# A change to a kernel

A Trainium2 kernel in Tile. Each change is traced through the code before it is run; then its result is given, and at the end why.

## The inputs

From the reference program:

~~~python
D_MODEL = 2048
BATCH = 1
SEQ = 256
DEPTH = 1
RET_HEADS = 4
RET_HEAD_DIM = 256
RET_WIDTH = RET_HEADS * RET_HEAD_DIM
RET_CHUNK = 128
RET_ROPE_THETA = 10000.0
MOBA_HEADS = 8
MOBA_HEAD_DIM = 128
MOBA_WIDTH = MOBA_HEADS * MOBA_HEAD_DIM
MOBA_BLOCK = 256
MOBA_TOPK = 3
MOBA_Q_CHUNK = 64
ROPE_THETA = 500000.0
ROT_DIM = MOBA_HEAD_DIM // 4
D_FF = 5632
CONV_WIDTH = 3
EPS = 1e-6
IN_SIZES = (RET_WIDTH, RET_WIDTH, RET_WIDTH, RET_WIDTH,
            MOBA_WIDTH, MOBA_WIDTH, MOBA_WIDTH,
            D_MODEL, D_MODEL)
IN_TOTAL = sum(IN_SIZES)
kernel_name = "hybrid_retention_moba_convffn"
_drawn_inputs = setup_inputs
def setup_inputs(seed: int = 0) -> dict:
    key = jax.random.key(seed)
    ks = jax.random.split(key, 14)
    f32 = jnp.float32
    def normal(k, shape, scale):
        return jax.random.normal(k, shape, f32) * scale
    def gain(k, shape):
        return 1.0 + 0.05 * jax.random.normal(k, shape, f32)
    return {
        "x": jax.random.normal(ks[0], (BATCH, SEQ, D_MODEL), f32),
        "attn_norm_w": gain(ks[1], (DEPTH, D_MODEL)),
        "w_in": normal(ks[2], (DEPTH, D_MODEL, IN_TOTAL), D_MODEL ** -0.5),
        "ret_norm_w": gain(ks[3], (DEPTH, RET_WIDTH)),
        "w_ret_up": normal(ks[4], (DEPTH, RET_WIDTH, D_MODEL), RET_WIDTH ** -0.5),
        "w_moba_up": normal(ks[5], (DEPTH, MOBA_WIDTH, D_MODEL), MOBA_WIDTH ** -0.5),
        "w_out": normal(ks[6], (DEPTH, D_MODEL, D_MODEL), D_MODEL ** -0.5),
        "ffn_norm_w": gain(ks[7], (DEPTH, D_MODEL)),
        "w_ffn_up": normal(ks[8], (DEPTH, D_MODEL, 2 * D_FF), D_MODEL ** -0.5),
        "conv_w": normal(ks[9], (DEPTH, CONV_WIDTH, 2 * D_FF), CONV_WIDTH ** -0.5),
        "conv_b": normal(ks[10], (DEPTH, 2 * D_FF), 0.01),
        "w_ffn_down": normal(ks[11], (DEPTH, D_FF, D_MODEL), D_FF ** -0.5),
        "final_norm_w": gain(ks[12], (D_MODEL,)),
    }
def setup_inputs(seed=0):
    import zlib
    import numpy as np
    out = dict(_drawn_inputs(seed))
    spreads = {}
    factors = {'ret_norm_w': 3.491, 'conv_b': 8.0}
    for name, (base, spread) in spreads.items():
        noise = np.random.default_rng([zlib.crc32(name.encode()), seed]).standard_normal(out[name].shape)
        drawn = base * np.exp(spread * noise) if base else spread * noise
        out[name] = __import__('jax').numpy.asarray(drawn.astype(out[name].dtype))
    for name, factor in factors.items():
        out[name] = (out[name] * factor).astype(out[name].dtype)
    return out
~~~

## The kernel

This version passes the check below. Parts that the changes do not touch are left out, as marked.

~~~python
import functools
from contextlib import ExitStack
import numpy as np
import concourse.bass as bass
import concourse.tile as tile
from concourse import mybir
from concourse._compat import with_exitstack
F32 = mybir.dt.float32
F32R = mybir.dt.float32r
AF = mybir.ActivationFunctionType
OP = mybir.AluOpType
AX = mybir.AxisListType
PSUM = bass.MemoryType.PSUM
P = 128
S = 256
NT = S // P
D = 2048
KD = D // P
RH, RD = 4, 256
MH, MD = 8, 128
DFF = 5632
NFB = DFF // P
CW = 512
EPS = 1e-6
MASKED = -1e30
V_ATTN, V_RET, V_FFN, V_CONV = 0, 16, 24, 40
NVEC = V_CONV + 4 * 2 * NFB
RAW_BUFS, PART_BUFS = 5, 4
def pieces_in():
    rw, mw = RH * RD, MH * MD
    rq, rk, rv, rg = 0, rw, 2 * rw, 3 * rw
    mq = 4 * rw
    mk, mv = mq + mw, mq + 2 * mw
    gr = mq + 3 * mw
    gm = gr + D
    out = []
    for hg in range(2):
        for hp in range(2):
            h = 4 * hg + 2 * hp
            out.append(("mqk", h, [(b + MD * x, MD) for x in (h, h + 1) for b in (mk, mq)]))
            if hp == 0:
                out.append(("mv", hg, [(mv + CW * hg, CW)]))
    for hg in range(2):
        vg = [("rv", hg, [(rv + CW * hg, CW)]), ("rg", hg, [(rg + CW * hg, CW)])]
        qk = [("rqk", h, [(rk + RD * h, RD), (rq + RD * h, RD)]) for h in (2 * hg, 2 * hg + 1)]
        out += qk + vg if hg else vg + qk
    gates = [(("gr", c, [(gr + CW * c, CW)]), ("gm", c, [(gm + CW * c, CW)])) for c in range(D // CW)]
    return out, gates
def plan():
    first, gates = pieces_in()
    groups = [(k, n, "w_in", cols, D) for k, n, cols in first]
    for c in range(D // CW):
        for k, n, cols in gates[c]:
            groups.append((k, n, "w_in", cols, D))
        groups.append(("um", c, "w_moba_up", [(CW * c, CW)], MH * MD))
        groups.append(("ur", c, "w_ret_up", [(CW * c, CW)], RH * RD))
    for c in range(D // CW):
        groups.append(("wo", c, "w_out", [(CW * c, CW)], D))
    for f in range(0, NFB, 2):
        cols = [(b + P * x, P) for x in (f, f + 1) for b in (0, DFF)]
        groups.append(("up", f, "w_ffn_up", cols, D))
    for c in range(D // CW):
        groups.append(("dn", c, "w_ffn_down", [(CW * c, CW)], DFF))
    return groups
SEVEN = ((3, 4, 6, 7, 8, 10, 11, 12, 14, 15, 16, 18, 19), (1, 2, 3, 4, 6, 7, 8, 10, 11, 12, 14, 15, 16))
SEVEN_K = ((0, 1, 2, 3, 4, 5, 6, 7, 8, 9, 10, 11, 12), (4, 5, 8, 9, 11, 12, 10, 0, 1, 2, 3, 6, 7))
IN_PLACE = (3, 6, 10, 14, 18, 23, 32, 36)
SUMS_IN_UP = (6, 10, 12, 14, 18, 20, 22, 24, 28, 32, 36, 38, 40)
SUMS_FROM = {1: (1, "xb2"), 2: (2, "xb1"), 3: (3, "xb1"), 4: (4, "q1"), 5: (5, "q1"), 6: (6, "ua"), 8: (7, "wa"),
             10: (8, "xb1"), 11: (9, "xb1"), 12: (10, "xb2"), 13: (11, "ua"), 15: (12, "wa"), 27: (0, "q1"), 28: (1, "q1"),
             30: (2, "ua"), 31: (3, "wa"), 33: (6, "xb2"), 35: (7, "ua")}
RELOADS, WEIGHTS_AT = (13, 16, 34, 36), 15
PAD = 8
SEVEN_GATES, SEVEN_OUT = ((4, 5, 6),) + ((0, 1, 3, 4, 6),) * 2 + ((0, 1, 2, 4, 5, 6),), ((3, 4, 5), (1, 2, 4))
GATES_AT, SUMS_AT_ONCE = 56, (4, 12, 15, 18, 24, 27, 30, 36, 40, 51, 57, 60)
SUMS_IN_GATES = (0, 9, 33)
MADE_NEAR = {25: (19, 21)}
PREPARED_AT = (5, 19, 23, 27, 31, 33, 35, 38, 40, 43, 46, 51)
PREPARED_IN = "p01p01p01p10"
def paired(first, where, n):
    rest = list(range(len(where), n))
    out = []
    for i in range(n):
        k = where.index(i) if i in where else rest.pop(0)
        out.append((i in where, [(g, k) for g in first]))
    return out
def middle():
    out = []
    for c in range(D // CW):
        out += paired([("gr", c), ("gm", c)], SEVEN_GATES[c], KD // 2)
        for g in (("um", c), ("ur", c)):
            out += [(False, [(g, k), (g, k + 1)]) for k in (0, 2)]
    for p in range(2):
        out += paired([("wo", 2 * p), ("wo", 2 * p + 1)], SEVEN_OUT[p], KD // 2)
    return out
def down():
    out = []
    for p, where in enumerate(SEVEN):
        c = 2 * p
        rest = list(range(len(where), NFB // 4 * 2))
        for i in range(NFB // 2):
            if p == 1 and i == NFB // 2 - 4:
                for d in (c, c + 1):
                    out += [(False, [(rest[j], d), (rest[j + 1], d)]) for j in (0, 2)]
                break
            k = SEVEN_K[p][where.index(i)] if i in where else rest.pop(0)
            out.append((i in where, [(k, c), (k, c + 1)]))
    return out
@with_exitstack
def block(ctx: ExitStack, tc: tile.TileContext, a):
    nc = tc.nc
    groups = plan()
    sb = ctx.enter_context(tc.tile_pool(name="sb", bufs=1))
    rp = ctx.enter_context(tc.tile_pool(name="rp", bufs=1, side="right"))
    wp = ctx.enter_context(tc.tile_pool(name="wp", bufs=1))
    wq = ctx.enter_context(tc.tile_pool(name="wq", bufs=1))
    ps = ctx.enter_context(tc.tile_pool(name="ps", bufs=1, space=PSUM))
    banks = ExitStack()
    spare = {"att": banks.enter_context(tc.tile_pool(name="psa", bufs=1, space=PSUM))}
    px = ctx.enter_context(tc.tile_pool(name="px", bufs=1))
    left, right = ExitStack(), ExitStack()
    dr = ctx.enter_context(tc.tile_pool(name="dr", bufs=1, space=bass.MemoryType.DRAM))
    above = ExitStack()
    ctx.enter_context(tc.manual_schedule())
    def pool(stack, name, side="left"):
        return stack.enter_context(tc.tile_pool(name=name, bufs=1, side=side))
    rt = pool(above, "rt", "right")
    def f32(ap):
        return ap.bitcast(F32)
    raws, parts = {}, {}
    wts = a["wts"]
    n_halves = wts.shape[0]
    at_half, order = {}, []
    for kind, n, _, _, rows in groups:
        at_half[kind, n] = sum(r for *_, r in groups[:len(at_half)]) // 256
    for kind, n, _, _, rows in groups:
        if kind == "gr" and n == 0:
            order += [at_half[g] + k for _, two in middle() for g, k in two]
        if kind == "up" or len(order) < at_half["gr", 0]:
            order += range(at_half[kind, n], at_half[kind, n] + rows // 256)
    order += [at_half["dn", c] + k for _, two in down() for k, c in two]
    down_at = n_halves // 2 - NFB
    ready = [GATES_AT + i for i, (seven, two) in enumerate(middle())
             if seven and i not in SUMS_AT_ONCE and i not in MADE_NEAR]
    near = {2 * (GATES_AT + i): i for i in MADE_NEAR}
    assert len(ready) == len(PREPARED_AT)
    ready += [down_at + i for i, (seven, _) in enumerate(down()) if seven and i not in IN_PLACE]
    ready = {2 * i: j for j, i in enumerate(ready)}
    in_gates = sorted(list(near) + [n for n, j in ready.items() if j < len(PREPARED_AT)])
    first_out = in_gates.index(min(n for n in in_gates if n >= 2 * (GATES_AT + 48)))
    differences = dr.tile([len(ready), P, 4 * CW], F32, name="differences")
    sums_kept = dr.tile([len(SUMS_IN_UP), P, 2 * CW], F32, name="sums_kept")
    def flat(tile):
        return tile.rearrange("p a b -> p (a b)")
    def make_ready(j, b, waits):
        n = next(n for n, i in ready.items() if i == j)
        def fetch():
            for h in range(2):
                nc.sync.dma_start(flat(b[:, 2 * h:2 * h + 2, :]), wts[order[n + h]])
        steps = [
            fetch,
            lambda: nc.vector.tensor_sub(b[:, 1:4:2, :], twice(b[:, 3, :]), b[:, 1:3, :]),
            lambda: nc.vector.tensor_sub(b[:, 2, :], b[:, 2, :], b[:, 1, :]),
            lambda: nc.vector.tensor_sub(b[:, 0, :], b[:, 0, :], b[:, 2, :]),
            lambda: nc.sync.dma_start(differences[j], flat(b))]
        for step, wait in zip(steps, waits + (0,)):
            step()
            for _ in range(wait):
                yield
    def spans(n):
        step = CW if n < 1 else 2 * CW
        return [slice(c, c + step) for c in range(0, 2 * CW, step)]
    def load(n, *some):
        if n < n_halves:
            if n not in raws:
                raws[n] = rp.tile([P, 2 * CW], F32, name="raw", bufs=RAW_BUFS)
            if n - 1 in ready:
                nc.sync.dma_start(raws[n][:, :CW], wts[order[n], :, :CW])
                nc.sync.dma_start(raws[n][:, CW:], differences[ready[n - 1], :, 3 * CW:])
                return
            for w in some or spans(n):
                nc.sync.dma_start(raws[n][:, w], wts[order[n], :, w])
    got = []
    def get_gate(u):
        if u < len(in_gates):
            if u == 0:
                got.extend(two_of(rt.tile([P, 2, 3, CW], F32, name="got", tag="p", bufs=1)))
            if in_gates[u] not in near:
                nc.sync.dma_start(flat(got[u % 2]), differences[ready[in_gates[u]], :, :3 * CW])
    def make_near(n, step):
        full, b22 = got[in_gates.index(n) % 2], big["tt"][in_gates.index(n) % 2]
        if step == 0:
            nc.sync.dma_start(flat(full[:, 0:2, :]), wts[order[n]])
            nc.sync.dma_start(full[:, 2, :], wts[order[n + 1], :, :CW])
            nc.sync.dma_start(b22, wts[order[n + 1], :, CW:])
        else:
            nc.vector.tensor_sub(full[:, 1, :], b22, full[:, 1, :])
            nc.vector.tensor_sub(full[:, 2, :], full[:, 2, :], full[:, 1, :])
            nc.vector.tensor_sub(full[:, 0, :], full[:, 0, :], full[:, 2, :])
    def split_gate(n, th, tl):
        u = in_gates.index(n)
        full = got[u % 2]
        if isinstance(th, list):
            for i in range(3):
                split2(th[i], tl[i], full[:, i, :])
        else:
            split2(th, tl, full)
        if u + 2 != first_out + 1:
            get_gate(u + 2)
    def part(n, *some):
        if n < n_halves:
            if n not in parts:
                parts[n] = [wp.tile([P, 2 * CW], F32R, name=x, bufs=PART_BUFS) for x in ("whi", "wlo")]
            for w in some or spans(n):
                split2(parts[n][0][:, w], parts[n][1][:, w], raws[n][:, w])
            if not some or some[0] == spans(n)[-1]:
                raws.pop(n)
                load(n + RAW_BUFS)
    def split2(hi, lo, full, scale=None):
        if scale is None:
            nc.scalar.activation(hi, full, AF.Copy)
            nc.vector.tensor_sub(lo, full, f32(hi))
        else:
            nc.scalar.activation(hi, full, AF.Copy, scale=scale)
            nc.vector.scalar_tensor_tensor(lo, full, scale, f32(hi), op0=OP.mult, op1=OP.subtract)
    stream, between = [], []
    def mm(out, a, b, to=between, **kw):
        to.append(lambda: nc.tensor.matmul(out, a, b, **kw))
    def mm3(out, ah, al, bh, bl, start, stop, **kw):
        mm(out, ah, bh, start=start, stop=False, **kw)
        mm(out, ah, bl, start=False, stop=False, **kw)
        mm(out, al, bh, start=False, stop=stop, **kw)
    def all3(products):
        for bank, edges, ah, al, bh, bl in products:
            for x in (ah, al):
                begin, end = edges(1)
                mm(bank, x, bh, start=begin, stop=end, to=stream)
        for bank, edges, ah, al, bh, bl in products:
            begin, end = edges(1)
            mm(bank, ah, bl, start=begin, stop=end, to=stream)
    def flip(out, full):
        between.append(lambda: nc.tensor.transpose(out, full, ident))
    def issue():
        middle = len(stream) // 2
        for one_mm in stream[:middle] + between + stream[middle:]:
            one_mm()
        stream.clear()
        between.clear()
    def att(name):
        return spare["att"].tile([P, 512], F32, name=name, tag="att", bufs=4)
    def first_pair():
        return ps.tile([P, 2, 512], F32, name="acc", bufs=2)
    def second_pair():
        if "up" not in spare:
            banks.close()
            spare.pop("att")
            spare["up"] = banks.enter_context(tc.tile_pool(name="psu", bufs=1, space=PSUM))
        return spare["up"].tile([P, 2, 512], F32, name="acc2", bufs=2)
    def pair(ap):
        return ap.rearrange("p (a t) -> p a t", a=2)
    def twice(ap):
        return ap[:, None, :].to_broadcast([ap.shape[0], 2, ap.shape[1]])
    def rsqrt(name, ss, n):
        nt = ss.shape[1]
        ms = sb.tile([P, nt], F32, name=name + "ms", bufs=2)
        nc.vector.tensor_scalar(ms, ss, 1.0 / n, EPS, op0=OP.mult, op1=OP.add)
        r = sb.tile([P, nt], F32, name=name, bufs=2)
        nc.gpsimd.tensor_tensor(r, ms, mhalf[:, :nt], op=OP.pow)
        return r
    def across(r):
        t = att("across")
        for j in range(NT):
            mm(t[:, j * P:(j + 1) * P], r[:, j:j + 1].to_broadcast([P, P]), ident, start=True, stop=True)
        return t[:, :S]
    tasks = []
    def spawn(task, *args, after=0):
        def stages():
            for _ in range(after):
                yield
            rest = task(*args)
            if rest is not None:
                yield from rest
        tasks.append(stages())
    def run_tasks():
        for g in list(tasks):
            try:
                next(g)
            except StopIteration:
                tasks.remove(g)
    sb.tile([P, PAD], F32, name="pad")
    vec = sb.tile([P, NVEC], F32, name="vec")
    ident = sb.tile([P, P], F32, name="ident")
    early = sb.tile([P, 1], F32, name="early")
    nc.gpsimd.memset(early, 1.0)
    mhalf = sb.tile([P, NT], F32, name="mhalf")
    nc.gpsimd.memset(mhalf, -0.5)
    xtiles = []
    for i, n in enumerate((4, 4, 2, 6)):
        x = px.tile([P, n, 2, S], F32R, name=f"xb{i}", bufs=1)
# ... lines 300 to 302 left out
    ot = {k: px.tile([P, 8, S], F32R, name="ot" + k) for k in ("rh", "rl", "mh", "ml")}
# ... lines 304 to 310 left out
    def load_x(k, n=4):
        if k % 8 == 0:
            x = big["xt"][k // 8] = wq.tile([P, 2, D // 2], F32, name="xt", tag=f"q{k // 8}", bufs=1)
            for i in range(2):
                xts[k // 4 + i] = x[:, i, :].rearrange("p (k t) -> p k t", t=S)
        nc.sync.dma_start(xts[k // 4][:, k % 4:k % 4 + n, :], a["xT"][:, k:k + n, :])
    def part_x(k):
        for j in range(k, min(k + 2, KD)):
            split2(xh[j], xl[j], xts[j // 4][:, j % 4, :], vec[:, V_ATTN + j:V_ATTN + j + 1])
            if k == 0:
                part(0, spans(0)[j])
    def setup():
        cst = {}
        def fetch(*names):
            for name in names:
                p = a[name].shape[0]
                cst[name] = p0.tile([p, a[name].shape[1]], F32, name=name)
                nc.sync.dma_start(cst[name], a[name])
        for _ in range(3):
            yield
        sums = p0.tile([P, NT, 2], F32, name="sums")
        rows = []
        def fetch_rows():
            i = len(rows)
            rows.append(big["xt"][i // 2][:, i % 2, :])
            nc.sync.dma_start(rows[i], xrows[:, i // 2, (i % 2) * D // 2:(i % 2 + 1) * D // 2])
        def square(i):
            nc.scalar.activation(rows[i], rows[i], AF.Square, accum_out=sums[:, i // 2, i % 2:i % 2 + 1])
# ... lines 339 to 351 left out
        k1["mask"] = p1.tile([P, P], F32, name="maskf")
# ... lines 353 to 355 left out
        ss = p0.tile([P, NT], F32, name="ss")
# ... lines 357 to 361 left out
        for name, p in (("rcos", P), ("mcos", P), ("msin", 32)):
            k1[name] = p1.tile([p, S], F32, name=name + "r")
            nc.vector.tensor_mul(k1[name], cst[name], b[:p])
        k1["rsin"] = p1.tile([P, 2, S], F32, name="rsinr")
# ... lines 366 to 368 left out
        k1["decay"] = p1.tile([P, RH, S], F32, name="decay")
        nc.sync.dma_start(k1["decay"], a["decay"])
        nc.sync.dma_start(vec[:, V_RET:], a["vec"][:, V_RET:])
    def keep_v(fulls, vh, vl):
        for t, full in enumerate(fulls):
            split2(vh[:, t], vl[:, t], full.rearrange("p (h d) -> p h d", h=vh.shape[2]), k1["r1"][:, t:t + 1])
    swap16 = [(i + 16) % 32 for i in range(32)]
    def summed(acc, name):
        full = p1.tile([P, 2, S], F32, name=name, tag="full", bufs=2)
        nc.scalar.activation(full, acc[:, :, S:], AF.Copy)
        nc.vector.tensor_add(full, acc[:, :, :S], full)
        return full
    def moba(full, h):
        sw = p1.tile([32, 2, S], F32, name="sw", tag="tmp", bufs=2)
# ... lines 383 to 387 left out
        both = p1.tile([P, 2, 2, S], F32R, name="mkq", tag="kq", bufs=4)
# ... lines 389 to 395 left out
        st = p1.tile([P, 3, 2], F32, name="st", bufs=2)
        pe = p1.tile([P, 384], F32, name="pe", bufs=2)
# ... lines 398 to 407 left out
        ri = p1.tile([P, 2], F32, name="ri", bufs=2)
# ... lines 409 to 417 left out
        th = p1.tile([P, 384], F32R, name="th", bufs=2)
        tl = p1.tile([P, 384], F32R, name="tl", bufs=2)
# ... lines 420 to 428 left out
    def retention(fulls, h):
        hv = slice((h % 2) * RD, (h % 2 + 1) * RD)
        hs, ls = [], []
        for full in fulls:
            b = p1.tile([P, 2, S], F32, name="rb", tag="tmp", bufs=2)
# ... lines 434 to 438 left out
        for full in fulls:
            both = p1.tile([P, 2, 2, S], F32R, name="rkq", tag="kq", bufs=4)
# ... lines 441 to 451 left out
        full = p1.tile([P, 384], F32, name="sd", tag="pe", bufs=2)
        nc.vector.tensor_mul(full[:, :S], s[:, :S], k1["decay"][:, h, :])
        rest = p1.tile([P, 2, P], F32, name="rest", bufs=1)
# ... lines 455 to 457 left out
        th = p1.tile([P, 384], F32R, name="rth", tag="th", bufs=2)
        tl = p1.tile([P, 384], F32R, name="rtl", tag="tl", bufs=2)
# ... lines 460 to 469 left out
        ss = p1.tile([P, NT], F32, name="rss", bufs=2)
        on = p1.tile([P, NT, RD], F32, name="on", **({"tag": "full", "bufs": 2} if h == 3 else {"bufs": 1}))
# ... lines 472 to 493 left out
    def renew_x():
        x = px.tile([P, 6, 2, S], F32R, name="xb3", bufs=1)
        for j in range(3):
            xtiles[5 + j] = x[:, 2 * j:2 * j + 2]
        for k in range(10, KD):
            xb[k] = xtiles[k // 2][:, k % 2]
            xh[k], xl[k] = xb[k][:, 0, :], xb[k][:, 1, :]
    def flips(full, two, c, gates):
# ... lines 502 to 507 left out
        for b in range(2):
            k = 4 * c + 2 * b
            if gates:
                if len(big["mh"]) == c:
                    for x, tag in zip("hl", (("mgh2", "mgl2"), ("room", "g4"))[c - 2]):
                        big["m" + x].append(big["pm"].tile([P, 4, S], F32R, name=f"mg{x}{c}", tag=tag, bufs=1))
# ... lines 514 to 518 left out
    def x2_half(pool_x, tag):
        return pool_x.tile([P, NT, 2 * CW], F32, name="x2", tag=tag, bufs=1)
    def x2_of(c, n=1):
        return big["x2"][c // 2][:, :, c % 2 * CW:(c % 2 + n) * CW]
    def squares(c):
        x2 = x2_of(c)
        for t in range(NT):
            nc.scalar.activation(big["junk"], x2[:, t, :], AF.Square, accum_out=big["ss2"][:, t, c:c + 1])
    def second_norm():
        ss = sb.tile([P, NT], F32, name="ss2t")
        nc.vector.reduce_sum(ss, big["ss2"], axis=AX.X)
        r = rsqrt("r2", ss, D)
        yield
        b = across(r)
        yield
        big["r2b"] = sb.tile([P, S], F32, name="r2b")
        nc.vector.tensor_copy(big["r2b"], b)
    def ffn_slot(f):
        if f < 8:
            return ot["rh"][:, f, :], ot["rl"][:, f, :]
        if f < 16:
            return ot["mh"][:, f - 8, :], ot["ml"][:, f - 8, :]
        return big["gh"][:, f - 16, :], big["gl"][:, f - 16, :]
# ... lines 542 to 561 left out
    def finish(acc, t, more):
        c, half = D // CW - 1, CW // 2
        x3, v3 = [x[:, t, :] for x in big["x2"]], slice(CW, 2 * CW)
        ms = sb.tile([P, 3], F32, name="r3ms", bufs=2)
        r = sb.tile([P, 1], F32, name="r3", bufs=2)
# ... lines 567 to 588 left out
        for h, b, e in ((0, 3, 4), (1, 0, 2), (1, 2, 3), (1, 3, 4)):
            v = x3[h][:, b * half:e * half]
            if (h, b) == (1, 3):
                nc.vector.scalar_tensor_tensor(v, v, r, wf[:, half:], op0=OP.mult, op1=OP.mult)
            elif t == 0 and (h, b) == (1, 0):
                nc.scalar.activation(v, v, AF.Copy, scale=r)
            else:
# ... lines 596 to 598 left out
    def by_k(*tiles):
        return [[x[:, k, :] for k in range(x.shape[1])] for x in tiles]
    def opened(kind, n):
        if kind in ("mv", "rv"):
            if kind == "mv":
                now[kind, n] = [ot["m" + x][:, 4 * n:4 * n + 4, :].rearrange("p h (t d) -> p t h d", t=NT) for x in "hl"]
            else:
                now[kind, n] = [ot["r" + x][:, 4 * n:4 * n + 4, :].rearrange("p (h t) d -> p t h d", t=NT) for x in "hl"]
        elif kind == "rg":
            now[kind, n] = p1.tile([P, NT, CW], F32, name="gate", bufs=1)
        if kind == "rv" and n == 1:
            right.close()
            big["pg"] = pool(right, "pg", "right")
        return xh, xl
    def gated(c):
        return [big[pg].tile([P, NT, CW], F32, name=name, bufs=1) for pg, name in (
            ("pg" if c % 2 == 0 else "pg2", f"sr{c % 2}"), ("pg", "sm"))]
    def middle_pool():
        assert not tasks, len(tasks)
        left.close()
        pm = big["pm"] = pool(left, "pm")
        big["pg2"] = pool(right, "pg2", "right")
        for x in "hl":
            big["m" + x] = [pm.tile([P, 4, S], F32R, name=f"mg{x}{c}") for c in range(2)]
        big["room"] = two_of(pm.tile([P, 2, CW], F32, name="room"))
        big["tt"] = two_of(pm.tile([P, 2, CW], F32, name="tt"))
        big["th"], big["tl"] = (pm.tile([P, 3, CW], F32R, name="t" + x) for x in "hl")
    def closed(kind, n, acc, more):
        if kind in ("mv", "rv"):
            if kind == "mv":
                both = p1.tile([P, NT, CW], F32, name="vfull", tag="gate", bufs=1)
                fulls = [both[:, t, :] for t in range(NT)]
            else:
                fulls = [p1.tile([P, CW], F32, name="vfull", tag="full", bufs=2) for _ in range(NT)]
            for t, full in enumerate(fulls):
                nc.scalar.activation(full, acc[:, t, :], AF.Copy)
            spawn(keep_v, fulls, *now[kind, n], after=0 if kind == "rv" else 1 if n else 3)
        elif kind == "rg":
            for t in range(NT):
                nc.scalar.activation(now[kind, n][:, t, :], acc[:, t, :], AF.Silu, scale=k1["r1"][:, t:t + 1])
        elif kind == "mqk":
            for x, t in enumerate((acc, more)):
                spawn(moba, summed(t, "mfull"), n + x, after=5 + x if n == 0 else 2 * x)
        elif kind == "rqk":
            spawn(retention, [summed(t, "rfull") for t in (acc, more)], n)
        elif kind == "up":
            if n == 0:
                assert not tasks, len(tasks)
                left.close()
                right.close()
                above.close()
                pf = big["pf"] = pool(left, "pf")
                big["gh"], big["gl"] = (pf.tile([P, NFB - 16, S], F32R, name="g" + x) for x in "hl")
                big["s4"] = pf.tile([P, 2, 4, P], F32R, name="made", tag="wa", bufs=1)
                ua, ub = (pf.tile([P, n * S + 4], F32, name=x, bufs=1) for x, n in (("ua", 4), ("ub", 6)))
                y1, u1 = ua[:, :2 * S], ua[:, 2 * S:]
                u0, y0 = ub[:, :2 * S + 4], ub[:, 2 * S + 4:4 * S + 4]
                g = pf.tile([P, 2 * S], F32, name="g")
                big["room"] = [ub[:, 4 * S + 4:]]
                big["u"], big["y"] = [pair(u0), pair(u1)], [pair(y0), pair(y1)]
                big["g"], big["junk"] = two_of(pair(g)), g
                for u in big["u"]:
                    nc.vector.memset(u[:, :, 0:2], 0.0)
            spawn(ffn, acc, n)
            spawn(ffn, more, n + 1, after=2)
    idle = p1.tile([P, 2, S], F32, name="idle", tag="tmp", bufs=2)
# ... lines 665 to 683 left out
    spawn(setup)
    def wide_products(accs, k0, halves, nk, blocks):
        tiles = [(k0 + 2 * h + j, hl, b, slice(j * CW + b * P, j * CW + (b + 1) * P))
                 for h, hl in enumerate(halves) for j in range(2) for b in blocks]
        for kt, (hi, _), b, w in tiles:
            mm(accs[b], hi[:, w], xb[kt], start=kt == 0, stop=False, to=stream)
        for kt, (_, lo), b, w in tiles:
            mm(accs[b][:, :S], lo[:, w], xh[kt], start=False, stop=kt == nk - 1, to=stream)
    def split_three(th, tl, tt):
        if len(tt) == 3:
            th, tl = [turned_round(x if isinstance(x, list) else three(x)) for x in (th, tl)]
            for one in zip(th, tl, tt):
                split2(*one)
        else:
            split2(th, tl, tt[3])
    def seven_parts(n, tt, th, tl, first=None, whole=True):
        r, q = raws.pop(n), raws.pop(n + 1)
        b11, b21, b12, b22 = r[:, :CW], r[:, CW:], q[:, :CW], q[:, CW:]
        for i in range(2):
            parts[n + i] = [wp.tile([P, 2 * CW], F32R, name=x, bufs=PART_BUFS) for x in ("whi", "wlo")]
# ... lines 704 to 708 left out
        split2(*parts[n + 1], q)
        if first is not None:
            first()
        if whole:
# ... lines 713 to 715 left out
    def turned_round(x):
        return [x[1], x[2], x[0]]
    def three(tile):
        return [tile[:, x, :] for x in range(3)]
    def two_blocks(k, kind="dn"):
        f = 2 * k
        if kind in ("gr", "gm"):
            return [xtiles[k][:, :, x, :] for x in range(2)]
        if kind in ("um", "ur", "wo"):
# ... lines 725 to 732 left out
    def sums_tile(pool_k, tag):
        return pool_k.tile([P, 2, 4, P], F32R, name="s", tag=tag, bufs=1)
    def gate_sums(k):
        if k % 2 == 0:
            big.setdefault("sums", []).append(wq.tile([P, 2, 2, 4, P], F32R, name="s", tag=f"q{1 - k // 2}", bufs=1))
        return big["sums"][k // 2][:, k % 2]
    def seven_sums(k, out, kind="dn", later=False):
# ... lines 740 to 749 left out
        def rest():
            hi, lo = out[:, 0], out[:, 1]
            nc.scalar.activation(hi, sums, AF.Copy)
            nc.vector.tensor_sub(lo, sums, f32(hi))
# ... lines 754 to 758 left out
    def close_sums():
        while open_sums:
            open_sums.pop(0)()
    def get_sums(k, tag):
        if tag in ("xb1", "q1"):
            if k % 2 == 0:
                big[tag] = (px if tag == "xb1" else wq).tile([P, 2, 2, 4, P], F32R, name="s", tag=tag, bufs=1)
            s = big[tag][:, k % 2]
        else:
            s = sums_tile(px if tag == "xb2" else big["pf"], tag)
        big["s", "dn", k] = s
        nc.sync.dma_start(f32(s).rearrange("p a i t -> p (a i t)"), sums_kept[k])
    def get_differences(j):
        n = sevens[j] if j < len(sevens) else None
        if n in ready:
            nc.sync.dma_start(flat(big["got"][j % 2]), differences[ready[n], :, :3 * CW])
    def split_differences(j, th, tl):
        split2(th, tl, big["got"][j % 2])
        if j == 1:
            big["got"][1] = big["pf"].tile([P, 3, CW], F32, name="got", tag="ub", bufs=1)
        get_differences(j + 2)
    def seven_products(xs, sums, t124, accs, halves):
        def a(t, kk):
            return [x[:, kk, t * P:(t + 1) * P] for x in xs]
        def b(half, kk):
            return [x[:, kk * CW:(kk + 1) * CW] for x in halves[half]]
        ss = [[sums[:, x, i, :] for x in range(2)] for i in range(4)]
        t1, t2, t4 = t124
        all3([(accs.bank(key), functools.partial(accs.edges, key), *x, *y) for key, x, y in (
            ((0, 0), a(0, 0), b(0, 0)), ((0, 1), ss[3], b(1, 0)), ("e0", a(0, 1), b(0, 1)), ("e3", ss[2], b(1, 1)),
            ("e1", ss[0], t1), ("e2", ss[1], t2), ((1, 0), a(1, 0), t4))])
    def plain_products(two, xs_of, accs, halves):
        some = []
        for (k, j), (hi, lo) in zip(two, halves):
            xs = xs_of(k)
            for kk in range(2):
                w = slice(kk * CW, (kk + 1) * CW)
                some += [(accs.bank((t, j)), functools.partial(accs.edges, (t, j)),
                          *(x[:, kk, t * P:(t + 1) * P] for x in xs), hi[:, w], lo[:, w]) for t in range(NT)]
        all3(some)
    class Banks:
        def __init__(self, main, extra, slots):
            self.main, self.extra, self.left = main, extra, {}
            for seven, two in slots:
                keys = [(0, 0), (0, 1), (1, 0), "e0", "e1", "e2", "e3"] if seven else [
                    (t, j) for j in two for t in range(NT) for _ in range(2)]
                for key in keys:
                    self.left[key] = self.left.get(key, 0) + 3
            self.fresh = set(self.left)
        def bank(self, key):
            if isinstance(key, str):
                return self.extra[int(key[1])]
            return self.main[key[1]][key[0]]
        def edges(self, key, n):
            begin = key in self.fresh
            self.fresh.discard(key)
            self.left[key] -= n
            return begin, self.left[key] == 0
    def two_of(t):
        return [t[:, i, :] for i in range(2)]
    def gathered(banks_of, c, v):
        e = [banks_of.bank(f"e{i}") for i in range(4)]
        (x11, x12), (x21, x22) = [[x2_of(c + j)[:, t, :] for j in range(2)] for t in range(NT)]
        nc.scalar.activation(v, e[2], AF.Copy)
        nc.vector.tensor_add(x11, e[0], x11)
        nc.vector.tensor_add(v, e[0], v)
        nc.vector.tensor_add(x12, x12, v)
        nc.vector.tensor_add(x12, e[1], x12)
        yield
        nc.vector.tensor_add(v, e[3], v)
        nc.vector.tensor_add(x21, x21, v)
        nc.vector.tensor_add(x22, x22, v)
        nc.vector.tensor_add(x22, e[1], x22)
    def gates_gathered(banks_of, sr, sm):
        e = [banks_of.bank(f"e{i}") for i in range(4)]
        nc.scalar.activation(sr[:, 0, :], e[0], AF.Copy)
        nc.vector.tensor_add(sm[:, 0, :], e[2], sr[:, 0, :])
        nc.vector.tensor_add(sr[:, 1, :], e[3], sm[:, 0, :])
        nc.vector.tensor_add(sm[:, 1, :], e[1], sr[:, 1, :])
        nc.vector.tensor_add(sm[:, 0, :], e[1], sm[:, 0, :])
    def gates_done(banks_of, sr, sm):
        for j, out in enumerate((sr, sm)):
            for t in range(NT):
                nc.vector.tensor_add(out[:, t, :], banks_of.bank((t, j)), out[:, t, :])
                nc.scalar.activation(out[:, t, :], out[:, t, :], AF.Sigmoid, scale=k1["r1"][:, t:t + 1])
    def times(two, out):
        for t in range(NT):
            nc.vector.tensor_mul(out[:, t, :], two[t], out[:, t, :])
    def summed_up(two, c):
        for t in range(NT):
            x2 = x2_of(c)[:, t, :]
            nc.vector.tensor_add(x2, two[t], x2)
    def middle_slots(slot):
        slots = middle()
        fa, fb = two_of(first_pair()), two_of(first_pair())
        sr, sm = gated(0)
        t124 = [two_of(p1.tile([P, 2, CW], F32R, name="t", tag="kq", bufs=4)) for _ in range(3)]
        th, tl = [list(x) for x in zip(*t124)]
        t124 = turned_round(t124)
        for i, (seven, two) in enumerate(slots):
            c, q = divmod(i, 12)
            out = i >= 48
            if out:
                q = i - 48
            kind = two[0][0][0]
            if i == 0:
                at = Banks([fa, fb], [], [(sv, (0, 1)) for sv, _ in slots[i:i + 8]])
                get_gate(0)
                get_gate(1)
            elif i == 4:
                z = [att("z") for _ in range(4)]
                fc, r = z[:2], [z[3], z[2]]
                at.extra = [fc[0], *r, fc[1]]
            elif not out and q == 0:
                at = Banks([fa, fb], [fc[0], *r, fc[1]], [(sv, (0, 1)) for sv, _ in slots[i:i + 8]])
            elif not out and q in (8, 10):
                at = Banks([r if q == 8 else fa], [], [(False, (0, 0))] * 2)
            elif out and q % 8 == 0:
                at = Banks(*(([fc, r], fa + fb) if q else ([fa, fb], fc + r)),
                           [(sv, (0, 1)) for sv, _ in slots[i:i + 8]])
            if out and q == 3:
                right.close()
                po = pool(right, "po", "right")
                big["junk"] = po.tile([P, CW], F32, name="junk")
                v = po.tile([P, CW], F32, name="v")
                for k in ("ss2", "ss3"):
                    big[k] = sb.tile([P, NT, 4 + (k == "ss3")], F32, name=k)
            if out and q == 0:
                big["x2"] = [x2_half(wq, f"q{i}") for i in range(2)]
            if out and q in (0, 1, 8, 9):
                h, t = q // 8, q % 8
                nc.sync.dma_start(big["x2"][h][:, t, :], xrows[:, t, 2 * CW * h:2 * CW * (h + 1)])
            if out and q % 8 == SEVEN_OUT[q // 8][-1] + 2:
                for _ in gather:
                    pass
                if q > 8:
                    turned = [flips(x2_of(j), bank, j, False)
                              for j, bank in enumerate((fa, fb))]
                    for g in turned:
                        next(g)
            elif out and q == 15:
                for g in turned:
                    for _ in g:
                        pass
            elif not out and q == SEVEN_GATES[c][-1] + 1:
                gates_gathered(at, sr, sm)
            if i == 8:
                middle_pool()
                th, tl = big["th"], big["tl"]
                t124 = turned_round(list(zip(three(th), three(tl))))
            n = 2 * (slot + 1)
            def summed_out():
                for j, bank in enumerate((fa, fb)):
                    summed_up(bank, j)
                    spawn(squares, j, after=1)
            if q == 0 and seven:
                times(r, sr)
            if i in (12, 36):
                split_three(th, tl, tt)
            if i + 1 < len(slots) and slots[i + 1][0] and n not in ready and n not in near:
                if out:
                    tt = got[len(in_gates) % 2]
                    tt = turned_round(three(tt)) + [tt]
                elif i < 8:
                    tt = [p1.tile([P, CW], F32, name="tt", tag=x, bufs=2) for x in ("tmp", "tmp", "full")]
                else:
                    tt = big["tt"] + [big["room"][0]]
                seven_parts(n, tt, th, tl, summed_out if out and q == 8 else run_tasks if i == 50 else None, i not in (11, 35))
                if i == 50:
                    get_gate(first_out + 1)
            else:
                if n in near:
                    b12, b22 = raws[n + 1][:, :CW], raws[n + 1][:, CW:]
                    nc.vector.tensor_sub(b22, b22, b12)
                part(n)
                part(n + 1)
                if (n in ready or n in near) and not seven:
                    split_gate(n, th, tl)
            close_sums()
            for at_i, steps in MADE_NEAR.items():
                if i in steps:
                    make_near(2 * (GATES_AT + at_i), steps.index(i))
            if i and q == 0:
                if not seven:
                    times(r, sr)
                nc.vector.tensor_add(sr, sr, sm)
                last_sr = sr
                if out:
                    spawn(flips, sr, fc, c - 1, True, after=1)
                else:
                    sr, sm = gated(c)
            if not out:
                if i == 46:
                    big["out"] = px.tile([P, 3, 2, 4, P], F32R, name="s", tag="xb3", bufs=1)
                if i in (46, 47):
                    seven_sums(i - 46, big["out"][:, i - 46], "wo")
                if q == 8:
                    gates_done(gates, sr, sm)
                    if c:
                        spawn(flips, last_sr, fc, c - 1, True)
                elif q == 10:
                    times(r, sm)
                if q == 7:
                    gates = at
            else:
                if q % 8 == SEVEN_OUT[q // 8][-1] + 1:
                    gather = gathered(at, q // 8 * 2, v)
                    next(gather)
            run_tasks()
            if i in SUMS_IN_GATES:
                k = SUMS_IN_GATES.index(i) + 3
                seven_sums(k, gate_sums(k) if k < 4 else sums_tile(big["pm"], ("g4", "mgl2")[k - 4]), "gr", True)
            elif i == 49:
                big["room"] = big["tt"]
                seven_sums(2, big["out"][:, 2], "wo")
            halves = [parts.pop(2 * slot + h) for h in range(2)]
            if seven:
                k = two[0][1]
                seven_products(two_blocks(k, kind), big["s", "wo" if out else "gr", k], t124, at, halves)
            else:
                js = (0, 0) if two[0][0] == two[1][0] else (0, 1)
                plain_products([(k, j) for (_, k), j in zip(two, js)], lambda k: two_blocks(k, kind), at, halves)
            issue()
            if (n in ready or n in near) and seven:
                split_gate(n, th, tl)
            slot += 1
            if not out and q == 11:
                r, fa, fb, fc = fa, fb, fc, r
        renew_x()
        for j, bank in ((2, fc), (3, r)):
            summed_up(bank, j)
            spawn(flips, x2_of(j), bank, j, False, after=j - 2)
        for j in (2, 3):
            spawn(squares, j)
        spawn(second_norm, after=1)
        return slot
    def added(acc, c, squares=True):
        x3 = x2_of(c)
        nc.vector.tensor_add(x3, acc, x3)
        if squares:
            yield
            for t in range(NT):
                nc.scalar.activation(big["junk"], x3[:, t, :], AF.Square, accum_out=big["ss3"][:, t, c:c + 1])
    def weighted(c, n):
        x3 = x2_of(c, n)
        wf = big["wf"][:, c * CW:(c + n) * CW]
        nc.vector.tensor_mul(x3, x3, wf[:, None, :].to_broadcast([P, NT, n * CW]))
    def down_slots(slot):
        slots = down()
        per = len(slots) // 2
        tiles = [[first_pair(), first_pair()], None]
        th, tl = [big["t"][:, x:x + 3, :] for x in (0, 3)]
        t124 = turned_round(list(zip(three(th), three(tl))))
        room = wq.tile([P, 4, CW], F32, name="got", tag="q0", bufs=1)
        v = room[:, 3, :]
        big["got"] = [room[:, :3, :], wq.tile([P, 4, CW], F32, name="got1", tag="q1", bufs=1)[:, :3, :]]
        get_differences(1)
        done = 0
        for i, (seven, where) in enumerate(slots):
            p, q = divmod(i, per)
            if p == 0 and q == 3:
                tiles[1] = [second_pair(), second_pair()]
            if q == 0:
                at = Banks([two_of(x) for x in tiles[p]], [], [
                    (sv, [d - 2 * p for _, d in two]) for sv, two in slots[p * per:(p + 1) * per - 2 * p]])
# ... lines 1024 to 1026 left out
            next_seven = i + 1 < len(slots) and slots[i + 1][0]
            if next_seven and n not in ready:
                assert not seven
                full = big["got"][done % 2]
                seven_parts(n, turned_round(three(full)) + [full], th, tl, run_tasks if i == per else None)
                get_differences(done + 2)
            elif i + 1 < len(slots):
                part(n)
                part(n + 1)
                if next_seven and not seven:
                    split_differences(done, th, tl)
            if i in SUMS_FROM:
# ... lines 1039 to 1041 left out
            if i in RELOADS:
                h, t = divmod(RELOADS.index(i), 2)
                if h and not t:
                    big["x2"][1] = x2_half(px, "xb1")
                nc.sync.dma_start(big["x2"][h][:, t, :], orows[:, t, 2 * CW * h:2 * CW * (h + 1)])
            if q == SEVEN[p][-1] + 1:
                spawn(gathered, at, 2 * p, v)
            if p == 1 and q == WEIGHTS_AT:
                big["wf"] = wq.tile([P, NT, 2 * CW], F32, name="wf", tag="q1", bufs=1)
# ... lines 1051 to 1062 left out
            if seven:
                k = where[0][0]
                seven_products(two_blocks(k), big["s", "dn", k], t124, at, halves)
                issue()
            elif p == 1 and q >= per - 2:
                if q == per - 2:
                    held = list(zip(where, halves))
# ... lines 1070 to 1099 left out
                split_differences(done, th, tl)
            done += next_seven
            slot += 1
            if p == 0 and q == per - 1:
                assert not tasks, len(tasks)
                for d in range(2):
                    spawn(added, tiles[0][d], d)
    def products(kind, n, act, accs, kc, halves, tokens, nk):
        if len(accs) == 4:
            if kind == "up" and n > 0:
                wide_products(accs, 4 * kc, halves, nk, range(4))
            elif slot < 3:
                for h in range(2):
                    wide_products(accs, 4 * kc + 2 * h, halves[h:h + 1], nk, range(4))
            else:
                for blocks in ((0, 1), (2, 3)):
                    wide_products(accs, 4 * kc, halves, nk, blocks)
            return
        for h, (hi, lo) in enumerate(halves):
            for j in range(2):
                kt = 4 * kc + 2 * h + j
                begin, end = kt == 0, kt == nk - 1
                xs = [x[kt] for x in act]
                w = slice(j * CW, (j + 1) * CW)
                for t in tokens:
                    tok = slice(t * P, (t + 1) * P)
                    mm3(accs[t], xs[0][:, tok], xs[1][:, tok], hi[:, w], lo[:, w], begin, end, to=stream)
    def run_makers():
        for one in list(makers):
            if next(one, makers) is makers:
                makers.remove(one)
    sevens = [2 * (down_at + i) for i, (seven, _) in enumerate(down()) if seven]
    slot, makers = 0, []
    fetched_at = {}
    for j, at in enumerate(PREPARED_AT):
        fetched_at[at - 3] = j
    for kind, n, _, _, rows in groups:
        if kind == "gr" and n == 0:
            slot = middle_slots(slot)
        if kind in ("gr", "gm", "um", "ur", "wo", "dn"):
            continue
        nk = rows // P
        act = opened(kind, n)
        two_banks = second_pair if kind == "up" and n % 4 else first_pair
        acc = two_banks()
        accs = [acc[:, t, :] for t in range(NT)]
        more = two_banks() if kind in ("mqk", "rqk", "up") else None
        if more is not None:
            accs += [more[:, t, :] for t in range(NT)]
        for kc in range(nk // 4):
            for h in range(2):
                part_x(4 * slot + 4 + 2 * h)
                part(2 * slot + 2 + h)
            if kind == "rg" and n == 1 and kc in (1, 2):
                if kc == 1:
                    big["room"] = [p1.tile([P, CW], F32, name="room", tag=x, bufs=2) for x in ("tmp", "full")]
                seven_sums(kc - 1, gate_sums(kc - 1), "gr")
            if kind == "up" and n == 2:
                h, t = divmod(kc, 2)
                nc.sync.dma_start(orows[:, t, 2 * CW * h:2 * CW * (h + 1)], big["x2"][h][:, t, :])
            if kind == "up" and n in SUMS_IN_UP and kc in (1, 3):
                k = SUMS_IN_UP.index(n)
                if kc == 3:
                    nc.sync.dma_start(sums_kept[k], f32(big["s4"]).rearrange("p a i t -> p (a i t)"))
                else:
                    seven_sums(k, big["s4"])
            run_tasks()
            if kind == "rg" and n == 1 and kc == 3:
                seven_sums(2, gate_sums(2), "gr", True)
            if slot in fetched_at:
                j = fetched_at[slot]
                if PREPARED_IN[j] != "p":
                    b = wq.tile([P, 4, CW], F32, name="b", tag="q" + PREPARED_IN[j], bufs=1)
                else:
                    b = rt.tile([P, 6, CW], F32, name="b", tag="p", bufs=1)[:, :4, :]
                makers.append(make_ready(j, b, (PREPARED_AT[j] - slot, 0, 0, 1)))
            if kind == "up":
                j, at = divmod(2 * n + kc - 8, 4)
                j += len(PREPARED_AT)
                if at == 0 and j >= len(PREPARED_AT) and j in ready.values():
                    b = wq.tile([P, 4, CW], F32, name="b", tag=f"q{(j - len(PREPARED_AT)) % 2}", bufs=1)
                    makers.append(make_ready(j, b, (3, 1, 1, 2)))
            behind = kind in ("mqk", "rqk") and kc == nk // 4 - 1
            if not behind:
                run_makers()
            if kind == "up" and n == NFB - 2 and kc == 3:
                get_sums(0, "wa")
            halves = [parts.pop(2 * slot + h) for h in range(2)]
            products(kind, n, act, accs, kc, halves, range(NT), nk)
            issue()
            slot += 1
        closed(kind, n, acc, more)
        if behind:
            run_makers()
    assert slot == down_at and not makers
    big["t"] = px.tile([P, 6, CW], F32R, name="t", tag="xb3", bufs=1)
    down_slots(slot)
    assert not tasks and not between
    right.close()
    left.close()
    banks.close()
def stream(inputs):
    out = []
    for _, _, name, cols, rows in plan():
        w = inputs[name].reshape(rows, -1)
        w = np.concatenate([w[:, c:c + n] for c, n in cols], axis=1)
        out.append(w.reshape(rows // 256, 2, P, CW).transpose(0, 2, 1, 3).reshape(-1, P, 2 * CW))
    return np.concatenate(out, axis=0)
def constants():
    f = np.float32
    pos = np.arange(S, dtype=f)
    def angles(rot, theta):
        inv = f(theta) ** (-np.arange(0, rot, 2, dtype=f) / f(rot))
        ang = (pos[:, None] * inv[None, :]).astype(f).T
        return np.cos(ang).astype(f), np.sin(ang).astype(f)
    rcos, rsin = angles(RD, 10000.0)
    c, s = angles(MD // 4, 500000.0)
    mcos = np.concatenate([c, c, np.ones((MD - 32, S), f)])
    msin = np.concatenate([-s, s])
    lg = np.log1p(-np.exp2(f(-5) - np.arange(RH, dtype=f))).astype(f)
    diff = pos[None, :] - pos[:P, None]
    dec = np.where(diff >= 0, np.exp(lg[:, None, None] * np.maximum(diff, 0)[None]), 0).astype(f) * f(RD ** -0.5)
    decay = dec.transpose(1, 0, 2)
    i = np.arange(P)
    mask = np.where(i[None, :] <= i[:, None], f(0), f(MASKED))
    return {"rcos": rcos, "rsin": rsin, "mcos": mcos, "msin": msin, "decay": decay,
            "ident": np.eye(P, dtype=f), "mask": mask}
def kernel(**inputs):
    import concourse.bacc as bacc
    from concourse.bass_utils import run_bass_kernel_spmd
    arr = {k: np.asarray(v) for k, v in inputs.items()}
    x = arr["x"].reshape(S, D)
    def columns(v):
        return v.reshape(-1, P).T
    conv = np.concatenate([arr["conv_w"].reshape(3, -1), arr["conv_b"].reshape(1, -1)])
    conv = conv.reshape(4, 2 * NFB, P).transpose(2, 1, 0).reshape(P, -1)
    ins = {
        "wts": stream(arr),
        "x": x,
        "xT": x.T.reshape(KD, P, S).transpose(1, 0, 2),
        "vec": np.concatenate([columns(arr["attn_norm_w"]), columns(arr["ret_norm_w"]), columns(arr["ffn_norm_w"]),
                               conv], axis=1),
        "wf": arr["final_norm_w"],
        **constants(),
    }
    nc = bacc.Bacc("TRN2", target_bir_lowering=False, num_devices=1)
    arrays, aps = {}, {}
    for name, v in ins.items():
        v = np.ascontiguousarray(v)
        arrays[f"in_{name}"] = v
        aps[name] = nc.dram_tensor(f"in_{name}", v.shape, mybir.dt.from_np(v.dtype), kind="ExternalInput").ap()
    aps["out"] = nc.dram_tensor("out_0", (S, D), F32, kind="ExternalOutput").ap()
    with tile.TileContext(nc) as tc:
        block(tc, aps)
    r = run_bass_kernel_spmd(nc, [arrays], core_ids=[0])
    return r.results[0]["out_0"].reshape(1, S, D)
~~~

## The check

Each version is built for the chip and then run in the instruction-level simulator with its race detector on. The run must end, and the outputs must be finite and agree with the reference within bounds. A version can fail by a data race, a semaphore race, a deadlock, NaN or inf, wrong values, a read of memory that it has not written, or a refusal by the build. The simulator fills memory that was never written with NaN and refuses most reads of bytes that still belong to an earlier tile. Tile gives a tile its slot at its first write; tiles of one tag take their slots in the order in which the code first writes them, while other ready work may be reordered; a deadlock over slots is found when the kernel is built.

## Change 1, to the kernel above

~~~diff
--- before.py
+++ after.py
@@ -75,8 +75,8 @@
 GATES_AT, SUMS_AT_ONCE = 56, (4, 12, 15, 18, 24, 27, 30, 36, 40, 51, 57, 60)
 SUMS_IN_GATES = (0, 9, 33)
 MADE_NEAR = {25: (19, 21)}
-PREPARED_AT = (5, 19, 23, 27, 31, 33, 35, 38, 40, 43, 46, 51)
-PREPARED_IN = "p01p01p01p10"
+PREPARED_AT = (5, 19, 23, 27, 31, 33, 34, 38, 42, 46, 51, 55)
+PREPARED_IN = "p01p01p01p0p"
 def paired(first, where, n):
     rest = list(range(len(where), n))
     out = []
@@ -863,8 +863,6 @@
             kind = two[0][0][0]
             if i == 0:
                 at = Banks([fa, fb], [], [(sv, (0, 1)) for sv, _ in slots[i:i + 8]])
-                get_gate(0)
-                get_gate(1)
             elif i == 4:
                 z = [att("z") for _ in range(4)]
                 fc, r = z[:2], [z[3], z[2]]
@@ -938,6 +936,9 @@
             for at_i, steps in MADE_NEAR.items():
                 if i in steps:
                     make_near(2 * (GATES_AT + at_i), steps.index(i))
+            if i == 2:
+                get_gate(0)
+                get_gate(1)
             if i and q == 0:
                 if not seven:
                     times(r, sr)
@@ -1179,9 +1180,7 @@
                 if at == 0 and j >= len(PREPARED_AT) and j in ready.values():
                     b = wq.tile([P, 4, CW], F32, name="b", tag=f"q{(j - len(PREPARED_AT)) % 2}", bufs=1)
                     makers.append(make_ready(j, b, (3, 1, 1, 2)))
-            behind = kind in ("mqk", "rqk") and kc == nk // 4 - 1
-            if not behind:
-                run_makers()
+            run_makers()
             if kind == "up" and n == NFB - 2 and kc == 3:
                 get_sums(0, "wa")
             halves = [parts.pop(2 * slot + h) for h in range(2)]
@@ -1189,8 +1188,6 @@
             issue()
             slot += 1
         closed(kind, n, acc, more)
-        if behind:
-            run_makers()
     assert slot == down_at and not makers
     big["t"] = px.tile([P, 6, CW], F32R, name="t", tag="xb3", bufs=1)
     down_slots(slot)
~~~

### Trace

1. Hunks in order.
 - `PREPARED_AT` becomes (5, 19, 23, 27, 31, 33, 34, 38, 42, 46, 51, 55) and `PREPARED_IN` becomes `"p01p01p01p0p"`. This alters when the twelve makers run and which of the tags `p`, `q0`, `q1` holds their `b`.
 - `get_gate(0)` and `get_gate(1)` leave the `i == 0` branch of `middle_slots`.
 - They return under `if i == 2`, after `make_near`. Their first call creates `got` in `rt`, tag `p`, bufs=1.
 - `behind` disappears, and `run_makers()` is called in every slot of the main loop.
 - The call after `closed` goes.

2. Slot numbers. The first part has 14 groups of 4 slots: mqk0 0-3, mv0 4-7, then on to rv0 24-27, rg0 28-31, rqk 32-47, rv1 48-51, rg1 52-55. The gates start at 56, which equals `GATES_AT`. `middle()` gives 4*12+16 = 64 slots, 56 to 119. The `up` groups start at slot 120.

3. Maker life. `fetched_at[at - 3] = j`, and the waits are `(PREPARED_AT[j] - slot, 0, 0, 1)` plus 0. With at-3 = s: at s the fetch runs and the generator yields three times, so s, s+1 and s+2 end on yields. At s+3 all three `tensor_sub` run and it yields once. At s+4 comes `nc.sync.dma_start(differences[j], flat(b))`. So the store falls one slot after `PREPARED_AT[j]`.

4. Do two makers overlap on one tag?
 - Tag `p`: j0 2-6, j3 24-28, j6 31-35, j9 43-47, j11 52-56.
 - Tag `q0`: j1 16-20, j4 28-32, j7 35-39, j10 48-52.
 - Tag `q1`: j2 20-24, j5 30-34, j8 39-43.

 None overlaps. `gate_sums(0)` asks for `q1` at slot 53 and `gate_sums(2)` asks for `q0` at slot 55, both after the last store there. The q tags are free.

5. Does removing `behind` reorder anything harmful? The makers now run before `products` and `closed` in the last slot of mqk/rqk. They touch only their own `b`, `wts` and `differences`, and no step is skipped. The count per slot stays one, so step 3 holds.

6. j = 11 at the end of the loop. It is appended at slot 52 and `run_makers` runs at 52, 53, 54 and 55. Slot 55 does the three subtractions and stops at the final yield. The store needs a fifth call. Is there one at slot 56? The group `gr`, 0 enters `middle_slots(slot)`, whose printed body calls `run_tasks`, `get_gate`, `make_near` and `close_sums`, never `run_makers`. `run_tasks` walks only `tasks`. The gr/gm/um/ur/wo groups then hit `continue`. The next `run_makers()` is in `up`, n = 0, kc = 0, slot 120. In the earlier version the last maker had 51: fetch 48, store 52, inside the loop.

7. Consequence for tag `p`. At i = 2, slot 58, `get_gate(0)` creates `got` and its first write is `nc.sync.dma_start(flat(got[u % 2]), ...)`. That tag has one slot, held by j11's `b`, which is released only after all its accessors, the store included. The store is written at slot 120. Can the store move ahead of this fetch? The kernel enters `tc.manual_schedule()`, and both are DMAs issued from sync, so in written order the fetch stands ahead of the store on which its slot depends. The fetch waits for the release and the release waits behind the fetch. That is a cycle over slots.

8. Second consequence. The ready middle slots are i = 5, 6, 13, 16, 28, 37, 38, 41, 42, 52, 53, 58, so j11 serves i = 58, n = 228. `load(229)` reads `differences[11, :, 3*CW:]`, and `get_gate` reads its first 3*CW columns, both within the middle. No store to index 11 precedes them in the code, so they would take unwritten DRAM if execution got that far.

9. Is the moved `get_gate` itself late for its reader? `in_gates[0]` is i = 5. `split_gate` for it runs at i = 4 after i = 2, since `n = 2 * (slot + 1)`. `make_near` uses `got` first at i = 19. The move alone is in time, and it does not help with step 7, because at i = 2 the store is still 62 slots away.

10. Left-out lines in `seven_parts`, `seven_sums` and `flips` are not guessed at; nothing printed advances a maker there. The final `assert ... not makers` is met after slot 120 and does not catch this.

11. Weighing: the slot cycle on tag `p` is certain from the written order and is met at the build, before the simulator could see the unwritten `differences[11]`. Forecast: the build finds a deadlock between `got` and j11's `b`. The unwritten read is the lesser alternative.

Verdict before the run: it deadlocks (chance of passing: 4 in 100).

### Result

The version deadlocked.

~~~text
DeadlockException: Deadlock detected!
Tile got_3416 (needed by I-3417, InstDMACopy from kernel.py::189) is waiting for a slot of tag 'p' of pool 'rt' (bufs=1); all of that tag's slots are held by b_3101.
If the tiles on a line above must be live at the same time, raise bufs= for their tag or give some of them another tag.
  line 1249, in kernel: with tile.TileContext(nc) as tc:
~~~

## Trying a fix

Step 6, with step 7, found it: `b_3101` is the `b` of maker 11, whose store misses its fifth `run_makers()`, so `got_3416` never gets tag `p`. Changing the entry 55 to 54 puts the store in slot 55 and keeps the new order.

~~~diff
--- before.py
+++ after.py
@@ -76,5 +76,5 @@
 SUMS_IN_GATES = (0, 9, 33)
 MADE_NEAR = {25: (19, 21)}
-PREPARED_AT = (5, 19, 23, 27, 31, 33, 34, 38, 42, 46, 51, 55)
+PREPARED_AT = (5, 19, 23, 27, 31, 33, 34, 38, 42, 46, 51, 54)
 PREPARED_IN = "p01p01p01p0p"
 def paired(first, where, n):
~~~

Maker 11 now fetches in slot 51, subtracts in 54 and stores in 55, before `got` is first written in slot 58. Tag `p` was last used by maker 9 through slot 47, and 51 is a fresh key of `fetched_at`. Makers 10 and 11 share slots 51 and 52 on different tags. No space is added. The remaining risk is a second fault in the moved `get_gate` calls, whose first reader comes at `i == 4`, or in left-out lines. Chance of passing: 90 in 100.

The patched version passed the check.

The run confirms that an entry of 54 removes the deadlock, and that no second fault in the moved `get_gate` calls or the unconditional `run_makers()` fails the check. The patched version was not run on a chip. It cures the fault and adds no order beyond the needed store, giving up only one slot of maker 11's later start. The closing assert on `makers` still comes too late; one before `middle_slots(slot)` would name such a slip.

## Why change 1 failed

The rule is that a tile of a `bufs=1` tag gets the slot only after the last access to the tile that holds it, and in this kernel, with `tc.manual_schedule()` and with the store and the fetch both issued from sync, the store must therefore be written before the first write of `got`. The check states that a slot is given at the first write. The release after the last access is borne out by the run, since the patch moves the steps of maker 11 one slot earlier, which puts its store before the first write of `got`, and the deadlock is gone. Before the change, the last entry 51 put the last store at slot 52, ahead of `get_gate(0)` at slot 56. That maker's `b` was in `q0`, and the last store from a `b` in tag `p` was maker 9's, at slot 44.

On a chip. The build stops while the instructions are being ordered, so no program exists and nothing reaches a chip.

The trace in hindsight. The forecast of the deadlock was right. Step 6 decided it by counting the five calls needed against the four that come before the middle, and step 7 followed that to the tag and the tile. One figure does not hold: step 4 lists "j11 52-56", and step 3's "the store falls one slot after" fails for j = 11, since no call falls at 56 and the store comes at 120. Step 6 corrects this. The result settles step 7's doubt whether the store could move ahead of the fetch: it did not. Step 8's unwritten `differences[11]` was not run. The patched version does not have that fault, because its store is written at slot 55, before `load(229)` and the last gate fetch.

To carry over. When a change moves a generator's start later, count its remaining calls up to the end of the loop that advances it, and check that its last step comes before the first write of the tile that needs its slot, and before the first read of what that step stores.
